# A change to a kernel

A Trainium2 kernel in Tile. Each change is traced through the code before it is run; then its result is given, and at the end why.

## The inputs

From the reference program:

~~~python
D_MODEL = 1024
BATCH = 1
SEQ = 512
DEPTH = 1
POOL_WINDOWS = (2, 4, 8, 16)
POOL_GROUPS = len(POOL_WINDOWS)
POOL_WIDTH = D_MODEL // 2
POOL_GW = POOL_WIDTH // POOL_GROUPS
N_HEADS = 16
HEAD_DIM = 64
N_KV_GROUPS = 2
HPG = N_HEADS // N_KV_GROUPS
NSA_WIDTH = N_HEADS * HEAD_DIM
KV_WIDTH = N_KV_GROUPS * HEAD_DIM
CMP_LEN = 32
CMP_STRIDE = 16
CMP_HIDDEN = 256
SEL_BLOCK = 64
N_SEL = 16
WINDOW = 512
Q_BLOCK = 64
SEL_BONUS = 1e4
NEG_INF = -1e30
ROPE_THETA = 10000.0
D_FF = 4 * D_MODEL
RMS_EPS = 1e-6
IN_SIZES = (POOL_WIDTH, NSA_WIDTH, KV_WIDTH, KV_WIDTH, KV_WIDTH, KV_WIDTH, KV_WIDTH, KV_WIDTH, 3 * N_HEADS, 2 * D_MODEL)
N_IN = sum(IN_SIZES)
IN_SPLITS = tuple(int(v) for v in np.cumsum(IN_SIZES)[:-1])
kernel_name = 'hybrid_pool_nsa_gated_trunk'
_drawn_inputs = setup_inputs
def setup_inputs(seed: int = 0) -> dict:
    key = jax.random.key(seed)
    ks = jax.random.split(key, 20)
    f32 = jnp.float32
    def nrm(k, shape, fan_in):
        return jax.random.normal(k, shape, f32) * (fan_in ** -0.5)
    return {
        'x': jax.random.normal(ks[0], (BATCH, SEQ, D_MODEL), f32),
        'norm_mix': 1.0 + 0.05 * jax.random.normal(ks[1], (DEPTH, D_MODEL), f32),
        'w_in': nrm(ks[2], (DEPTH, D_MODEL, N_IN), D_MODEL),
        'w_pool': nrm(ks[3], (DEPTH, POOL_GROUPS, POOL_GW, POOL_GW), POOL_GW),
        'pool_scale': 1.0 + 0.1 * jax.random.normal(ks[4], (DEPTH, POOL_WIDTH), f32),
        'pe_k': 0.1 * jax.random.normal(ks[5], (DEPTH, CMP_LEN, HEAD_DIM), f32),
        'pe_v': 0.1 * jax.random.normal(ks[6], (DEPTH, CMP_LEN, HEAD_DIM), f32),
        'w_ck1': nrm(ks[7], (DEPTH, CMP_LEN * HEAD_DIM, CMP_HIDDEN), CMP_LEN * HEAD_DIM),
        'w_ck2': nrm(ks[8], (DEPTH, CMP_HIDDEN, HEAD_DIM), CMP_HIDDEN),
        'w_cv1': nrm(ks[9], (DEPTH, CMP_LEN * HEAD_DIM, CMP_HIDDEN), CMP_LEN * HEAD_DIM),
        'w_cv2': nrm(ks[10], (DEPTH, CMP_HIDDEN, HEAD_DIM), CMP_HIDDEN),
        'w_proj_pool': nrm(ks[11], (DEPTH, POOL_WIDTH, D_MODEL), POOL_WIDTH),
        'w_proj_nsa': nrm(ks[12], (DEPTH, NSA_WIDTH, D_MODEL), NSA_WIDTH),
        'w_out': nrm(ks[13], (DEPTH, D_MODEL, D_MODEL), D_MODEL),
        'norm_mlp': 1.0 + 0.05 * jax.random.normal(ks[14], (DEPTH, D_MODEL), f32),
        'w_ff1': nrm(ks[15], (DEPTH, D_MODEL, D_FF), D_MODEL),
        'w_ff2': nrm(ks[16], (DEPTH, D_FF, D_MODEL), D_FF),
        'norm_final': 1.0 + 0.05 * jax.random.normal(ks[17], (D_MODEL,), f32),
    }
def setup_inputs(seed=0):
    import zlib
    import numpy as np
    out = dict(_drawn_inputs(seed))
    spreads = {}
    factors = {'pe_k': 8.0, 'pe_v': 3.605}
    for name, (base, spread) in spreads.items():
        noise = np.random.default_rng([zlib.crc32(name.encode()), seed]).standard_normal(out[name].shape)
        drawn = base * np.exp(spread * noise) if base else spread * noise
        out[name] = __import__('jax').numpy.asarray(drawn.astype(out[name].dtype))
    for name, factor in factors.items():
        out[name] = (out[name] * factor).astype(out[name].dtype)
    return out
~~~

## The kernel

This version passes the check below. Parts that the changes do not touch are left out, as marked.

~~~python
from collections import deque
from contextlib import ExitStack
import numpy as np
import concourse.bacc as bacc
import concourse.bass as bass
import concourse.tile as tile
from concourse import mybir
from concourse._compat import with_exitstack
from concourse.bass_utils import run_bass_kernel_spmd
from concourse.masks import make_identity
F32 = mybir.dt.float32
FR = mybir.dt.float32r
AF = mybir.ActivationFunctionType
ALU = mybir.AluOpType
AX = mybir.AxisListType
D = 1024
S = 512
DFF = 4096
NH = 16
NPAIR = NH // 2
DH = 64
NT = S // 128
BIG = 1e30
EPS = 1e-6
C_COS, C_SIN, C_MASK, C_COSC, C_SINC, C_RC, C_VAL, C_CM = 0, 512, 1024, 1536, 1568, 1600, 1616, 1620
N_CST = 1620 + 128
def shape_constants():
# ... lines 28 to 31 left out
    def tables(pos):
        ang = (inv[p % (DH // 2)][:, None] * pos.astype(np.float32)[None, :]).astype(np.float32)
        return np.cos(ang).astype(np.float32), (np.sin(ang).astype(np.float32) * sign)
# ... lines 35 to 38 left out
    c[:, C_COSC:C_COSC + 32], c[:, C_SINC:C_SINC + 32] = -cc / 8, -sc / 8
    c[:, C_RC:C_RC + 16] = 1.0 / np.arange(1, 17, dtype=np.float32)[None, :]
    tok = np.arange(NT)[None, :] * 128 + p[:, None]
    c[:, C_VAL:C_VAL + NT] = tok >= 31
# ... lines 43 to 47 left out
def trunk(ctx: ExitStack, tc: tile.TileContext, A, out):
    nc = tc.nc
    PE, ACT, DVE, POOL = nc.tensor, nc.scalar, nc.vector, nc.gpsimd
    PSUM = bass.MemoryType.PSUM
    def pool(name, **kw):
        return tc.tile_pool(name=name, bufs=1, reuse_waits="tile", **kw)
# ... lines 54 to 58 left out
    w_f1, w_f2 = A["w_ff1"][0], A["w_ff2"][0]
    cp = ctx.enter_context(pool("const"))
    wp = ctx.enter_context(pool("weights"))
    ctx.enter_context(tc.manual_schedule())
    ident = cp.tile([128, 128], F32, name="ident")
    eps_t = cp.tile([128, 1], F32, name="eps_t")
    R1 = cp.tile([128, 8, S], FR, name="R1")
    R2 = cp.tile([128, 8, S], FR, name="R2")
    MA = cp.tile([128, 8, S], F32, name="MA")
    GB = cp.tile([128, 8, S], F32, name="GB")
    GBf = GB.rearrange("p j t -> p (j t)")
    WL = []
    RAW = 4
    def add_w(key, ap):
        WL.append((key, ap))
    def cols(w, c0, n=128):
        return w[:, c0:c0 + n].rearrange("(k p) c -> p k c", p=128)
    def add_cols(key, w, c0):
        add_w(key, [(cols(w, c0), 0)])
    def add_rows(key, w, r0, c0):
        add_w(key, [(w[r0:r0 + 256, c0:c0 + 512].rearrange("(k p) c -> p k c", p=128), 0)])
    def add_key(k):
        i = int(k[-1]) if k[-1].isdigit() else None
        if k in IN_COLS:
            add_cols(k, w_in, IN_COLS[k])
# ... lines 84 to 86 left out
        elif k[0] == "V":
            k0, k1 = ((0, 3), (3, 6), (6, 8))[i]
            wv = w_in[k0 * 128:k1 * 128, :].rearrange("(k p) c -> p k c", p=128)
            add_w(k, [(wv[:, :, 1920:2048], 0), (wv[:, :, 2176:2352], 128)])
        elif k == "wpool":
            add_w(k, [(w_pool.rearrange("g c d -> c g d"), 0)])
        elif k[:2] == "pp":
            add_w(k, [(w_pp[:, 256 * i:256 * i + 256].rearrange("(k p) c -> p k c", p=128), 0)])
        else:
            c0 = {"u": 0, "q": 512, "ga": 2352, "gb": 3376}[k[:-1]]
            add_cols(k, w_in, c0 + 128 * i)
    IN_COLS = {"ck": 1536, "cv": 1664, "ks": 1792, "kw": 2048}
    P1 = ["ck", "ks", "u0", "wk0", "kw", "wk1", "u1", "wk2", "q0", "wk3", "cv", "u2", "wv0", "q1", "wv1", "u3", "wv2",
          "q2", "wv3", "V0", "V1", "V2", "wpool"] + [f"ga{j}" for j in range(8)] + [f"pp{j}" for j in range(4)]
    FILL2 = ["q3", "gb0", "q4", "gb1", "q5", "gb2", "q6", "gb3", "q7", "gb4", "gb5", "gb6", "gb7"]
    AFTER = 2
    for k in P1 + FILL2:
        add_key(k)
    for j in range(8):
        add_cols(f"pn{j}", w_pn, 128 * j)
    for h in range(2):
        for i in range(4):
            add_rows(f"wo{h}{i}", w_o, 256 * i, 512 * h)
# ... lines 110 to 118 left out
    def emit_load():
        i = st["load"]
        if i >= len(WL):
            return
        st["load"] += 1
        key, segs = WL[i]
        a = segs[0][0].shape[1]
        b = sum(s.shape[2] for s, _ in segs)
        assert a * b <= 1024
        t = wp.tile([128, 1024], F32, tag="raw", bufs=RAW, name=f"raw{i}")
        v = t[:, :a * b].rearrange("p (a b) -> p a b", a=a)
        for s, o in segs:
            nc.sync.dma_start(v[:, :, o:o + s.shape[2]], s)
        raws[i] = (t, a, b)
    part = {}
    def emit_prep_half():
        if "h" not in part:
            i = st["prep"]
            if i >= len(WL):
                return
            while st["load"] <= i:
                emit_load()
            if WL[i][0] in dest:
                h, l = dest[WL[i][0]][:2]
            else:
                h = wp.tile([128, 1024], FR, tag="wh", bufs=2, name=f"wh{i}")
                l = wp.tile([128, 1024], FR, tag="wl", bufs=2, name=f"wl{i}")
            part.update(h=h, l=l, half=0)
        i, h, l = st["prep"], part["h"], part["l"]
        t, a, b = raws[i]
        n = a * b
        cut = (a // 2) * b
        sl = slice(0, cut) if part["half"] == 0 else slice(cut, n)
        if sl.stop > sl.start:
            ACT.activation(h[:, sl], t[:, sl], AF.Copy)
            DVE.tensor_tensor(l[:, sl], t[:, sl], h[:, sl].bitcast(F32), op=ALU.subtract)
        if part["half"] == 0:
            part["half"] = 1
            return
        part.clear()
        st["prep"] += 1
        raws.pop(i)
        emit_load()
        hls[i] = (h[:, :n].rearrange("p (a b) -> p a b", a=a), l[:, :n].rearrange("p (a b) -> p a b", a=a))
    def ahead():
        i = st["prep"]
        if i >= len(WL) or i > st["use"] + 3:
            return
        place = dest.get(WL[i][0], (None, None, "ring"))[2]
        if any(dest.get(WL[j][0], (None, None, "ring"))[2] == place for j in range(st["use"], i)):
            return
        emit_prep_half()
    def use(key):
        i = st["use"]
        st["use"] += 1
        assert WL[i][0] == key, (WL[i][0], key)
        while st["prep"] <= i:
            emit_prep_half()
        return hls.pop(i)
    def mms(ps, prods, first=True, last=True):
        n = len(prods)
        for j, (a, b) in enumerate(prods):
            PE.matmul(ps, a, b, start=first and j == 0, stop=last and j == n - 1, skip_group_check=True)
    def split_products(aH, aL, bH, bL):
        return [(aH, bH), (aH, bL), (aL, bH)]
    def pieces(ps, prods, k=4):
        n = len(prods)
        step = (n + k - 1) // k
        for s in range(0, n, step):
            e = min(n, s + step)
            mms(ps, prods[s:e], first=s == 0, last=e == n)
            ahead()
            yield
    side = deque()
    def step_side():
        for _ in range(len(side)):
            g = side.popleft()
            try:
                next(g)
                side.append(g)
            except StopIteration:
                pass
    def drain_side():
        while side:
            step_side()
    def run(gen):
        for _ in gen:
            step_side()
    hT = (R1, R2)
    def fm_products(wH, wL, xT, sub=0, nk=8, tok=slice(0, S)):
        prods = []
        for k in range(nk):
            prods += split_products(wH[:, k, 128 * sub:128 * sub + 128], wL[:, k, 128 * sub:128 * sub + 128],
                                    xT[0][:, k, tok], xT[1][:, k, tok])
        return prods
    def fm_halves(keys, psp, posts, tag, xT):
        ws, ps = [], []
        for h in range(2):
            tok = slice(256 * h, 256 * h + 256)
            for i, k in enumerate(keys):
                if h == 0:
                    ws.append(use(k))
                    ps.append(psp.tile([128, S], F32, tag=tag[0], bufs=tag[1], name="psF"))
                prods = fm_products(ws[i][0], ws[i][1], xT, tok=tok)
                for j, (a, b) in enumerate(prods):
                    PE.matmul(ps[i][:, tok], a, b, start=h == 0 and j == 0, stop=h == 1 and j == len(prods) - 1,
                              skip_group_check=True)
                    if j % 12 == 11:
                        ahead()
                        step_side()
                if h == 1:
                    r = posts[i](ps[i])
                    if r is not None:
                        side.append(r)
                yield
    def fm(key, psp, post, xT=hT, sub=0, nk=8):
        wH, wL = use(key) if isinstance(key, str) else key
        ps = psp.tile([128, S], F32, tag="F", bufs=2, name="psF")
        yield from pieces(ps, fm_products(wH, wL, xT, sub, nk))
        r = post(ps)
        if r is not None:
            side.append(r)
    def bcast(v, n):
        return bass.AP(tensor=v.tensor, offset=v.offset, ap=[[0, 128], [1, n]])
    POOL.memset(eps_t, EPS)
    tick = cp.tile([128, 1], F32, name="tick")
    ACT.activation(tick, eps_t, AF.Sqrt)
    op = ctx.enter_context(pool("op"))
    oT = op.tile([128, 8, S], F32, name="oT")
    oTf = oT.rearrange("p j t -> p (j t)")
    at = ExitStack()
    ap = at.enter_context(pool("att"))
    cst = ap.tile([128, N_CST], F32, name="cst")
    KH = [ap.tile([128, 4, 2, 128], FR, name=f"KH{g}") for g in range(2)]
    KL = [ap.tile([128, 4, 2, 128], FR, name=f"KL{g}") for g in range(2)]
    VV = ap.tile([128, 4, 2, 2, 128], FR, name="VV")
    GT = ap.tile([128, NT, 48], F32, name="GT")
    KC = [ap.tile([128, 64], FR, name=f"KC{g}") for g in range(2)]
    VC = [[ap.tile([128, 128], FR, name=f"VC{g}{o}") for o in range(2)] for g in range(2)]
    PC = ap.tile([128, NT, 128], F32, name="PC")
    rows = oTf[0:36, 2080:2208]
    w2 = {kv: oTf[:, 2208 + 128 * i:2336 + 128 * i].rearrange("p (k c) -> p k c", k=2) for i, kv in enumerate("kv")}
    e1 = ExitStack()
    ps1 = e1.enter_context(pool("ps1", space=PSUM))
    c0 = ExitStack()
    p0 = c0.enter_context(pool("p0"))
    grow = p0.tile([1, D], F32, name="grow")
    ones = p0.tile([1, 128], F32, name="ones")
    gB = p0.tile([128, D], F32, name="gB0")
    xt = [p0.tile([128, D], F32, name=f"x{i}") for i in range(NT)]
    nc.sync.dma_start(xt[0], x_d[0:128, :])
    ACT.dma_start(xt[1], x_d[128:256, :])
    nc.sync.dma_start(grow, A["norm_mix"])
    emit_load()
    nc.sync.dma_start(xt[2], x_d[256:384, :])
    ACT.dma_start(xt[3], x_d[384:512, :])
    emit_load()
    nc.sync.dma_start(rows[0:16, :], A["pe_k"][0].rearrange("(j a) d -> j (a d)", a=2))
    nc.sync.dma_start(rows[16:32, :], A["pe_v"][0].rearrange("(j a) d -> j (a d)", a=2))
    nc.sync.dma_start(rows[32:36, :], A["pool_scale"][0].rearrange("(g c) -> g c", c=128))
    emit_load()
    emit_load()
    nc.sync.dma_start(cst, A["cst"])
    for kv in "kv":
        nc.sync.dma_start(w2[kv], A[f"w_c{kv}2"][0].rearrange("(k p) c -> p k c", p=128))
    make_identity(nc, ident)
    POOL.memset(ones, 1.0)
    psg = [ps1.tile([128, 512], F32, tag="M", bufs=2, name="psM") for _ in range(2)]
    for h in range(2):
        PE.matmul(psg[h], ones, grow[:, 512 * h:512 * h + 512], start=True, stop=True)
        ACT.activation(gB[:, 512 * h:512 * h + 512], psg[h], AF.Copy)
    rr = [p0.tile([128, 3], F32, name=f"r{i}") for i in range(NT)]
    trs = {}
    def sums0(i):
        junk = p0.tile([128, D], F32, tag="junk", bufs=1, name="junk")
        ACT.activation(junk, xt[i], AF.Square, accum_out=rr[i][:, 0:1])
        ACT.activation(rr[i][:, 1:2], rr[i][:, 0:1], AF.Sqrt, bias=eps_t, scale=1.0 / D)
        DVE.reciprocal(rr[i][:, 2:3], rr[i][:, 1:2])
        eng = DVE
        for h in range(2):
            c = slice(512 * h, 512 * h + 512)
            eng.scalar_tensor_tensor(xt[i][:, c], xt[i][:, c], rr[i][:, 2:3], gB[:, c], op0=ALU.mult, op1=ALU.mult)
    def turn0(i):
        trs[i] = []
        for a in range(2):
            pt = ps1.tile([128, 4, 128], F32, tag="V", bufs=4, name="psTr")
            for k in range(4):
                PE.transpose(pt[:, k, :], xt[i][:, 512 * a + 128 * k:512 * a + 128 * k + 128], ident)
            trs[i].append(pt)
    def evac0(i):
        sl = slice(128 * i, 128 * i + 128)
        for a in range(2):
            ks = slice(4 * a, 4 * a + 4)
            ACT.activation(hT[0][:, ks, sl], trs[i][a], AF.Copy)
            DVE.tensor_tensor(hT[1][:, ks, sl], trs[i][a], hT[0][:, ks, sl].bitcast(F32), op=ALU.subtract)
    sums0(0)
    sums0(1)
# ... lines 316 to 325 left out
    emit_prep_half()
    evac0(2)
    first_posts = []
    first = fm_halves(("ck", "ks"), ps1, (lambda ps: first_posts[0](ps), lambda ps: first_posts[1](ps)), ("F", 2), hT)
    next(first)
    turn0(3)
    evac0(3)
    c0.close()
    ACT.activation(tick, eps_t, AF.Sigmoid)
    cosT, sinT = cst[:, C_COS:C_COS + S], cst[:, C_SIN:C_SIN + S]
    cmask = cst[:, C_MASK:C_MASK + S]
    POOL.memset(PC, 0.0)
    for r in VC:
        for v in r:
            POOL.memset(v.bitcast(F32), 0.0)
    scored = {"pairs": 0, "rope": 0}
    def rope(ps, scale, done, after=0):
        scored["rope"] += 1
        xr = ap.tile([128, S], F32, tag="rx", bufs=1, name="rx")
        sw = ap.tile([128, S], F32, tag="rs", bufs=1, name="rs")
        ACT.activation(xr, ps, AF.Copy, scale=scale)
        for b in range(4):
            a = b ^ 1
            nc.sync.dma_start(sw[32 * b:32 * b + 32, :], xr[32 * a:32 * a + 32, :])
        yield
        hs = [slice(0, S // 2), slice(S // 2, S)]
        for c in hs:
            POOL.tensor_tensor(xr[:, c], xr[:, c], cosT[:, c], op=ALU.mult)
            yield
        for c in hs:
            POOL.tensor_tensor(sw[:, c], sw[:, c], sinT[:, c], op=ALU.mult)
            yield
        for c in hs:
            yield
            DVE.tensor_tensor(xr[:, c], xr[:, c], sw[:, c], op=ALU.add)
        while scored["pairs"] < after:
            yield
        for _ in done(xr):
            yield
        scored["rope"] -= 1
    def k_done(br):
        def done(k):
            for g in range(2):
                src = k[64 * g:64 * g + 64, :].rearrange("p (a b) -> p a b", a=4)
                for h in range(2):
                    ACT.activation(KH[g][64 * h:64 * h + 64, :, br, :], src, AF.Copy)
                yield
                for h in range(2):
                    DVE.tensor_tensor(KL[g][64 * h:64 * h + 64, :, br, :], src,
                                      KH[g][64 * g:64 * g + 64, :, br, :].bitcast(F32), op=ALU.subtract)
        return done
    Q = {}
    def q_done(p):
        def done(q):
            t = ap.tile([128, 2, S], FR, tag="Q", bufs=3, name="Q")
            DVE.tensor_copy(t[0:64, 0, :], q[0:64, :])
            DVE.tensor_copy(t[64:128, 1, :], q[64:128, :])
            yield
            DVE.tensor_tensor(t[64:128, 0, :], q[0:64, :], t[0:64, 0, :].bitcast(F32), op=ALU.subtract)
            yield
            DVE.tensor_tensor(t[0:64, 1, :], q[64:128, :], t[64:128, 1, :].bitcast(F32), op=ALU.subtract)
            Q[p] = t
        return done
    with ExitStack() as c1:
        p1 = c1.enter_context(pool("p1"))
        w2d = p1.tile([128, 2, 2, 128], F32, name="w2d")
        for h in range(2):
            POOL.tensor_scalar(w2d[:, :, 0, 64 * h:64 * h + 64], w2["k"], 1.0, 1.0, op0=ALU.mult, op1=ALU.mult)
            for e in range(2):
                POOL.tensor_scalar(w2d[:, :, 1, 64 * h + 32 * e:64 * h + 32 * e + 32],
                                   w2["k"][:, :, 32 - 32 * e:64 - 32 * e], 1.0, 1.0, op0=ALU.mult, op1=ALU.mult)
        pec = p1.tile([128, 36], F32, name="pec")
        wkt = [p1.tile([128, 1024], FR, name=f"wkt{e}") for e in range(2)]
        for k in P1:
            if k[:2] in ("wk", "wv"):
                dest[k] = wkt + ["wkt"]
        def cmp_first(kv):
            def post(ps):
                b0 = 0 if kv == "k" else 2048
                kc = GBf[:, b0:b0 + 1024].rearrange("p (g t) -> p g t", g=2)
                for g in range(2):
                    ACT.activation(kc[0:64, g, :], ps[64 * g:64 * g + 64, :], AF.Copy)
                    ACT.activation(kc[64:128, g, 0:S - 1], ps[64 * g:64 * g + 64, 1:S], AF.Copy)
                a = GBf[:, b0 + 1024:b0 + 2048].rearrange("p (j n) -> p j n", j=16)
                POOL.memset(a[:, :, 31:64:32], 0.0)
                o = 0 if kv == "k" else 16
                for g in range(2):
                    v = bass.AP(tensor=kc.tensor, offset=kc[:, g, :].offset,
                                ap=[list(kc.ap[0]), [2, 16], [16, 31]])
                    DVE.tensor_tensor(a[:, :, 32 * g:32 * g + 31], v,
                                      pec[:, o:o + 16, None].to_broadcast([128, 16, 31]), op=ALU.add)
                t = p1.tile([128, 16, 128], FR, tag="cA", bufs=1, name="cA")
                DVE.tensor_copy(t[:, :, 0:64], a)
                DVE.tensor_tensor(t[:, :, 64:128], a, t[:, :, 0:64].bitcast(F32), op=ALU.subtract)
                cA[kv] = t
            return post
        cA = {}
        cps = {}
        def cmp_mlp1(kv, i):
            if i == 0:
                cps[kv] = ps1.tile([128, 256], F32, tag="V", bufs=4, name="psC1")
            ps = cps[kv]
            wH, wL = use(f"w{kv}{i}")
            for k in range(4):
                for w in (wH, wL):
                    PE.matmul(ps, cA[kv][:, 4 * i + k, :], w[:, k, :], start=i == 0 and k == 0 and w is wH,
                              stop=i == 3 and k == 3 and w is wL, skip_group_check=True)
            ahead()
            yield
            ahead()
            if i == 3:
                side.append(cmp_rest(kv, ps))
        def cmp_rest(kv, ps):
            t = oTf[0:64, 1056:2080].rearrange("p (a n) -> p a n", a=4)
            z, b, c = t[:, 0], t[:, 1], t[:, 2]
            ACT.activation(b, ps[64:128, :], AF.Copy)
            DVE.tensor_tensor(z, ps[0:64, :], b, op=ALU.add)
            yield
            DVE.tensor_tensor(b, z, z, op=ALU.mult)
            DVE.tensor_scalar(b, b, 0.044715, 1.0, op0=ALU.mult, op1=ALU.add)
            DVE.tensor_tensor(b, b, z, op=ALU.mult)
            ACT.activation(c, b, AF.Tanh, scale=float(np.sqrt(2.0 / np.pi).astype(np.float32)))
            yield
            DVE.scalar_tensor_tensor(b, c, 1.0, z, op0=ALU.add, op1=ALU.mult)
            yield
            yield
            yield
            pt = ps1.tile([128, 2, 64], F32, tag="M", bufs=2, name="psM")
            for i in range(2):
                PE.transpose(pt[:, i, :], b[:, 128 * i:128 * i + 128], ident[0:64, 0:64])
            gt = p1.tile([128, 2, 64], F32, tag="cg", bufs=2, name="cg")
            ACT.activation(gt, pt, AF.Copy, scale=0.5)
            yield
            yield
            pm = ps1.tile([128, 2, 64], F32, tag="M", bufs=2, name="psM")
            if kv == "k":
                for e in range(2):
                    for i in range(2):
                        PE.matmul(pm[:, e, :], w2d[:, i, e, :], gt[:, i, :], start=i == 0, stop=i == 1,
                                  skip_group_check=True)
                yield
                kk = p1.tile([128, 2, 64], F32, name="kk")
                for e, o in ((0, C_COSC), (1, C_SINC)):
                    DVE.tensor_tensor(kk[:, e, :].rearrange("p (g n) -> p g n", g=2),
                                      pm[:, e, :].rearrange("p (g n) -> p g n", g=2),
                                      cst[:, None, o:o + 32].to_broadcast([128, 2, 32]), op=ALU.mult)
                DVE.tensor_tensor(kk[:, 0, :], kk[:, 0, :], kk[:, 1, :], op=ALU.add)
                for g in range(2):
                    DVE.tensor_copy(KC[g][:, 0:32], kk[:, 0, 32 * g:32 * g + 32])
                    DVE.tensor_tensor(KC[g][:, 32:64], kk[:, 0, 32 * g:32 * g + 32], KC[g][:, 0:32].bitcast(F32),
                                      op=ALU.subtract)
            else:
                for i in range(2):
                    PE.matmul(pm[0:64, 0, :], gt[:, i, :], w2["v"][:, i, :], start=i == 0, stop=i == 1,
                              skip_group_check=True)
                yield
                for g in range(2):
                    for o in range(2):
                        r = slice(32 * o, 32 * o + 32)
                        DVE.tensor_copy(VC[g][o][r, 0:64], pm[32 * g:32 * g + 32, 0, :])
                        DVE.tensor_tensor(VC[g][o][r, 64:128], pm[32 * g:32 * g + 32, 0, :],
                                          VC[g][o][r, 0:64].bitcast(F32), op=ALU.subtract)
        wpl = [p1.tile([128, 4, 128], FR, name=f"wpl{e}") for e in range(2)]
        dest["wpool"] = [w.rearrange("p g c -> p (g c)") for w in wpl] + ["wpool"]
        yd = [p1.tile([128, 4, S], FR, name=f"yd{e}") for e in range(2)]
        def pool_mix(g):
            def post(ps):
                w = 2 << g
                u = oTf[:, 528 * (g % 2):528 * (g % 2) + 528]
                DVE.memset(u[:, 0:16], 0.0)
                ACT.activation(u[:, 16:], ps, AF.Copy)
                yield
                cur = u
                sh = 1
                while sh < w:
                    nx = GBf[:, 2560 + 528 * (sh % 3 - 1):2560 + 528 * (sh % 3)]
                    eng = DVE if sh == 1 else POOL
                    eng.tensor_tensor(nx[:, sh:], cur[:, sh:], cur[:, 0:16 + S - sh], op=ALU.add)
                    eng.tensor_copy(nx[:, 0:sh], u[:, 0:sh])
                    cur = nx
                    sh *= 2
                    yield
                d = GBf[:, 2048:2560]
                DVE.scalar_tensor_tensor(d, cur[:, 16:], 1.0 / w, u[:, 16:], op0=ALU.mult, op1=ALU.subtract)
                DVE.tensor_tensor(d[:, 0:w], cur[:, 16:16 + w], cst[:, C_RC:C_RC + w], op=ALU.mult)
                DVE.tensor_tensor(d[:, 0:w], d[:, 0:w], u[:, 16:16 + w], op=ALU.subtract)
                DVE.tensor_copy(yd[0][:, g, :], d)
                DVE.tensor_tensor(yd[1][:, g, :], d, yd[0][:, g, :].bitcast(F32), op=ALU.subtract)
            return post
        def project_v():
            psv = [ps1.tile([128, 304], F32, tag="V", bufs=4, name=f"psV{i}") for i in range(NT)]
            for i in range(3):
                wH, wL = use(f"V{i}")
                nk = wH.shape[1]
                for t in range(NT):
                    sl = slice(128 * t, 128 * t + 128)
                    prods = []
                    for k in range(nk):
                        prods += split_products(hT[0][:, 3 * i + k, sl], hT[1][:, 3 * i + k, sl], wH[:, k, :],
                                                wL[:, k, :])
                    mms(psv[t], prods, first=i == 0, last=i == 2)
                    ahead()
                    yield
            for t in range(NT):
                pv = psv[t][:, 0:256].rearrange("p (b g d) -> p b g d", b=2, g=2)
                ACT.activation(VV[:, t, :, :, 0:64], pv, AF.Copy)
                DVE.tensor_tensor(VV[:, t, :, :, 64:128], pv, VV[:, t, :, :, 0:64].bitcast(F32), op=ALU.subtract)
                ACT.activation(GT[:, t, :], psv[t][:, 256:304], AF.Sigmoid)
        def pool_out(g):
            ps = ps1.tile([128, S], F32, tag="F", bufs=2, name="psF")
            mms(ps, split_products(wpl[0][:, g, :], wpl[1][:, g, :], yd[0][:, g, :], yd[1][:, g, :]))
            sc = pec[:, 32 + g:33 + g]
            ACT.activation(yd[0][:, g, :], ps, AF.Copy, scale=sc)
            DVE.scalar_tensor_tensor(yd[1][:, g, :], ps, sc, yd[0][:, g, :].bitcast(F32), op0=ALU.mult,
                                     op1=ALU.subtract)
        first_posts += [cmp_first("k"), lambda ps: rope(ps, -0.125, k_done(0))]
        next(first)
        pr = ps1.tile([128, 36], F32, tag="M", bufs=2, name="psM")
        PE.transpose(pr, rows, ident[0:36, 0:36])
        DVE.tensor_copy(pec, pr)
        for _ in first:
            pass
        for k in P1[2:]:
            i = int(k[-1]) if k[-1].isdigit() else None
            if k == "kw":
                run(fm(k, ps1, lambda ps: rope(ps, -0.125, k_done(1))))
            elif k == "cv":
                run(fm(k, ps1, cmp_first("v")))
            elif k[0] == "w" and k != "wpool":
                run(cmp_mlp1(k[1], i))
            elif k[0] == "u":
                run(fm(k, ps1, pool_mix(i)))
            elif k[0] == "q":
                run(fm(k, ps1, lambda ps, i=i: rope(ps, 1.0, q_done(i))))
            elif k == "V0":
                run(project_v())
            elif k == "wpool":
                use(k)
            elif k[:2] == "ga":
                def post(ps, j=i):
                    ACT.activation(MA[:, j, :], ps, AF.Sigmoid)
                run(fm(k, ps1, post))
                if i < 4:
                    pool_out(i)
            elif k[:2] == "pp":
                w = use(k)
                for e in range(2):
                    def post(ps, jj=2 * i + e):
                        DVE.tensor_tensor(MA[:, jj, :], ps, MA[:, jj, :], op=ALU.mult)
                    run(fm(w, ps1, post, xT=yd, sub=e, nk=4))
        drain_side()
    e1.close()
    with ExitStack() as c2:
        p2 = c2.enter_context(pool("p2"))
        ps2 = c2.enter_context(pool("ps2", space=PSUM))
        def fill2():
            for k in FILL2:
                i = int(k[-1])
                if k[0] == "q":
                    while scored["rope"]:
                        yield True
                    post = (lambda i: lambda ps: rope(ps, 1.0, q_done(i), i - 2))(i)
                else:
                    def post(ps, i=i):
                        ACT.activation(GB[:, i, :], ps, AF.Copy)
                yield from fm(k, ps2, post)
        filler = fill2()
        fdone = [0]
        def fill(n=1):
            for _ in range(n):
                if next(filler, True):
                    return False
                fdone[0] += 1
            return True
        PTc = {}
        def cmp_scores(p):
            g = p // 4
            ps = ps2.tile([128, NT, 2, 64], F32, tag="S", bufs=3, name="psC")
            for qb in range(NT):
                for h in range(2):
                    PE.matmul(ps[:, qb, h, :], Q[p][:, h, 128 * qb:128 * qb + 128], KC[g], start=True, stop=True,
                              skip_group_check=True)
            w = p2.tile([128, NT, 2, 64], F32, tag="cw", bufs=1, name="cw")
            s8 = p2.tile([128, 3, 8], F32, tag="c8", bufs=1, name="c8")
            ACT.activation(w, ps, AF.Copy)
            cm = cst[:, C_CM:C_CM + 128].rearrange("p (q n) -> p q n", q=NT)
            wl = w[:, :, :, 0:32]
            wf = w.rearrange("p q h n -> p (q h) n")[:, :, 0:32]
            yield
            POOL.tensor_tensor(wl, wl, w[:, :, :, 32:64], op=ALU.add)
            for h in range(2):
                POOL.tensor_tensor(w[:, :, h, 0:32], w[:, :, h, 0:32], cm, op=ALU.add)
            yield
            yield
            DVE.tensor_reduce(s8[:, 0, :], wf, axis=AX.X, op=ALU.min)
            yield
            POOL.tensor_tensor(wf, wf, s8[:, 0, :, None].to_broadcast([128, 8, 32]), op=ALU.subtract)
            yield
            ACT.activation(wl, wl, AF.Exp, scale=-1.0)
            yield
            DVE.tensor_reduce(s8[:, 1, :], wf, axis=AX.X, op=ALU.add)
            DVE.reciprocal(s8[:, 2, :], s8[:, 1, :])
            r = s8[:, 2, :].rearrange("p (q h) -> p q h", q=NT)
            DVE.tensor_tensor(r, r, GT[:, :, 6 * p:6 * p + 6:3], op=ALU.mult)
            DVE.tensor_tensor(r, r, cst[:, C_VAL:C_VAL + NT, None].to_broadcast([128, NT, 2]), op=ALU.mult)
            yield
            POOL.tensor_tensor(PC[:, :, 0:64].rearrange("p q (h n) -> p q h n", h=2), wl,
                               r[:, :, :, None].to_broadcast([128, NT, 2, 32]), op=ALU.mult)
            yield
            yield
            pt = ps2.tile([128, S], F32, tag="T", bufs=2, name="psT")
            for qb in range(NT):
                PE.transpose(pt[:, 128 * qb:128 * qb + 128], PC[:, qb, :], ident)
            t = p2.tile([128, 2, S], FR, tag="pc", bufs=1, name="pc")
            ACT.activation(t[:, 0, :], pt, AF.Copy)
            DVE.tensor_tensor(t[:, 1, :], pt, t[:, 0, :].bitcast(F32), op=ALU.subtract)
            PTc[p] = t
        slots = []
        for p in range(NPAIR):
            for qb in (0, 1):
                for h in range(2):
                    slots.append((p, 0, None, qb, h))
            for br in range(2):
                for qb in (2, 3):
                    for h in range(2):
                        slots.append((p, 1, br, qb, h))
        live = {}
        PT = {}
        O = {}
        def score_pe(i):
            p, half, br, qb, h = slots[i]
            g = p // 4
            nb = qb + 1
            ps = ps2.tile([128, S], F32, tag="S", bufs=3, name="psS")
            q = Q[p][:, h, 128 * qb:128 * qb + 128]
            for K, a in ((KH[g], True), (KL[g], False)):
                if half == 0:
                    rhs, n = K[:, 0:nb, :, :], 256 * nb
                else:
                    rhs, n = K[:, 0:nb, br, :], 128 * nb
                PE.matmul(ps[:, 0:n], q, rhs, start=a, stop=not a, skip_group_check=True)
            live[i] = ps
        def blocks(i):
            p, half, br, qb, h = slots[i]
            nb = qb + 1
            if half == 0:
                return [(b, 128 * nb * b, nb) for b in range(2)]
            return [(br, 0, nb)]
        def smax(i):
            p, half, br, qb, h = slots[i]
            ps = live[i]
            sm = p2.tile([128, 3, 2], F32, tag="sm", bufs=4, name="sm")
            P = p2.tile([128, S], F32, tag="P", bufs=5, name="P")
            for e, (b, o, nb) in enumerate(blocks(i)):
                n = 128 * nb
                if half == 0:
                    s = ps[:, 0:2 * n].rearrange("p (a b c) -> p a b c", b=2, c=128)[:, :, b, :]
                else:
                    s = ps[:, 0:n].rearrange("p (a c) -> p a c", c=128)
                m = cmask[:, S - n:].rearrange("p (a c) -> p a c", c=128)
                DVE.tensor_tensor_reduce(out=s, in0=s, in1=m, scale=1.0, scalar=3e38, op0=ALU.add, op1=ALU.min,
                                         accum_out=sm[:, 0, e:e + 1])
            live[i] = (ps, sm, P)
        def expo(i):
            p, half, br, qb, h = slots[i]
            ps, sm, P = live[i]
            for e, (b, o, nb) in enumerate(blocks(i)):
                n = 128 * nb
                if half == 0:
                    s = ps[:, 0:2 * n].rearrange("p (a b c) -> p a b c", b=2, c=128)[:, :, b, :]
                else:
                    s = ps[:, 0:n].rearrange("p (a c) -> p a c", c=128)
                ACT.activation(P[:, o:o + n].rearrange("p (a c) -> p a c", c=128), s, AF.Exp,
                               bias=sm[:, 0, e:e + 1], scale=-1.0, accum_out=sm[:, 1, e:e + 1])
        def weight(i):
            p, half, br, qb, h = slots[i]
            ps, sm, P = live[i]
            head = 2 * p + h
            bl = blocks(i)
            nb_ = len(bl)
            c = 3 * head + 1 + bl[0][0]
            DVE.reciprocal(sm[:, 2, 0:nb_], sm[:, 1, 0:nb_])
            DVE.tensor_tensor(sm[:, 2, 0:nb_], sm[:, 2, 0:nb_], GT[:, qb, c:c + nb_], op=ALU.mult)
            for e, (b, o, nb) in enumerate(bl):
                n = 128 * nb
                POOL.tensor_scalar(P[:, o:o + n], P[:, o:o + n], sm[:, 2, e:e + 1], 1.0, op0=ALU.mult, op1=ALU.mult)
        def pt_tile(i):
            p, half, br, qb, h = slots[i]
            key = (p, br, qb)
            if key not in PT:
                PT[key] = [p2.tile([128, 4, 2, 128], FR, tag=f"PT{e}", bufs=3, name="PT") for e in range(2)]
            return PT[key]
        def turn_pe(i):
            p, half, br, qb, h = slots[i]
            ps, sm, P = live[i]
            n = sum(b[2] for b in blocks(i))
            pt = ps2.tile([128, S], F32, tag="T", bufs=2, name="psT")
            for j in range(n):
                PE.transpose(pt[:, 128 * j:128 * j + 128], P[:, 128 * j:128 * j + 128], ident)
            live[i] = (pt, n)
        def turn_views(i):
            h = slots[i][4]
            pt, n = live[i]
            tH, tL = pt_tile(i)
            return pt[:, 0:128 * n].rearrange("p (a c) -> p a c", c=128), tH[:, 0:n, h, :], tL[:, 0:n, h, :]
        def turn_hi(i):
            src, dH, dL = turn_views(i)
            ACT.activation(dH, src, AF.Copy)
        def turn_lo(i):
            src, dH, dL = turn_views(i)
            DVE.tensor_tensor(dL, src, dH.bitcast(F32), op=ALU.subtract)
            live.pop(i)
        def pv(i):
            p, half, br, qb, h = slots[i]
            g = p // 4
            if (p, half) not in O:
                O[p, half] = [ps2.tile([128, 2, 2, 128], F32, tag="O", bufs=1, name="psO"), 2 if half == 0 else 4]
# ... lines 743 to 757 left out
        def o_evac(p, half):
            ps = O.pop((p, half))[0]
            t = p2.tile([64, 2, 2, 128], F32, tag="ot", bufs=1, name="ot")
            ACT.activation(t, ps[64:128], AF.Copy)
            for h in range(2):
                DVE.tensor_tensor(oT[64 * h:64 * h + 64, p, 256 * half:256 * half + 256].rearrange(
                    "p (q c) -> p q c", q=2), ps[0:64, :, h, :], t[:, :, h, :], op=ALU.add)
# ... lines 765 to 771 left out
        after = deque()
        LAG, PLAG = 4, 2
# ... lines 774 to 812 left out
    OT = (p3.tile([128, 8, S], FR, name="OH"), p3.tile([128, 8, S], FR, name="OL"))
# ... lines 814 to 816 left out
    X1 = [p3.tile([128, D], F32, name=f"x1_{t}") for t in range(NT)]
    gB = p3.tile([128, D], F32, name="gB1")
    sq = p3.tile([128, NT, 8], F32, name="sq")
# ... lines 820 to 822 left out
    def bank():
        return ps3.tile([128, S], F32, tag="B", bufs=8, name="psB")
    def fm3(key, post, xT):
        wH, wL = use(key)
        ps = bank()
        for _ in pieces(ps, fm_products(wH, wL, xT)):
            step_side()
        post(ps)
    def tm3(key, half, aT, post):
        ps = [bank() for _ in range(NT)]
        for i in range(4):
            wH, wL = use(f"{key}{half}{i}")
            for t in range(NT):
# ... lines 836 to 843 left out
                step_side()
    def tm3_resident(key, half, aT, post):
        ws = [use(f"{key}{half}{i}") for i in range(4)]
        for t in range(NT):
            ps = bank()
            sl = slice(128 * t, 128 * t + 128)
            prods = []
            for k in range(8):
                wH, wL = ws[k // 2]
                prods += split_products(aT[0][:, k, sl], aT[1][:, k, sl], wH[:, k % 2, :], wL[:, k % 2, :])
            for _ in pieces(ps, prods):
                step_side()
            post(t, ps)
    def keep(keys, tiles):
        for i, k in enumerate(keys):
            dest[k] = [t.rearrange("p k c -> p (k c)")[:, 1024 * i:1024 * i + 1024] for t in tiles] + [k]
    p4 = ctx.enter_context(pool("p4"))
    def add_x(t, h, ps):
        DVE.tensor_tensor(X1[t][:, 512 * h:512 * h + 512], ps, X1[t][:, 512 * h:512 * h + 512], op=ALU.add)
    def square_sum(t, h):
        junk = p4.tile([128, 512], F32, tag="junk", bufs=1, name="junk")
        ACT.activation(junk, X1[t][:, 512 * h:512 * h + 512], AF.Square, accum_out=sq[:, t, h:h + 1])
        if h == 0:
            DVE.tensor_scalar(sq[:, t, 2:3], sq[:, t, 0:1], 1.0 / D, EPS, op0=ALU.mult, op1=ALU.add)
    def normed(t, out_t):
        ACT.activation(sq[:, t, 3:4], sq[:, t, 1:2], AF.Sqrt, bias=sq[:, t, 2:3], scale=1.0 / D)
        DVE.reciprocal(sq[:, t, 4:5], sq[:, t, 3:4])
        for h in range(2):
            c = slice(512 * h, 512 * h + 512)
            DVE.scalar_tensor_tensor(out_t[:, c], X1[t][:, c], sq[:, t, 4:5], gB[:, c], op0=ALU.mult, op1=ALU.mult)
    with ExitStack() as c3:
        q3 = c3.enter_context(pool("q3"))
        mT = (q3.tile([128, 8, S], FR, name="mH"), q3.tile([128, 8, S], FR, name="mL"))
# ... lines 877 to 881 left out
            def post(ps, j=j):
                DVE.tensor_tensor(GB[:, j, :], ps, GB[:, j, :], op=ALU.mult)
                DVE.tensor_tensor(GB[:, j, :], GB[:, j, :], MA[:, j, :], op=ALU.add)
                ACT.activation(mT[0][:, j, :], GB[:, j, :], AF.Copy)
                DVE.tensor_tensor(mT[1][:, j, :], GB[:, j, :], mT[0][:, j, :].bitcast(F32), op=ALU.subtract)
            fm3(f"pn{j}", post, OT)
        def post0(t, ps):
            add_x(t, 0, ps)
            square_sum(t, 0)
        tm3("wo", 0, mT, post0)
        def to_fm(t):
            xs = q3.tile([128, D], F32, tag="xs", bufs=1, name="xs")
# ... lines 894 to 907 left out
        def post1(t, ps):
            PS1[t] = ps
            g = to_fm(t)
            next(g)
            side.append(g)
        tm3_resident("wo", 1, mT, post1)
    a4 = ctx.enter_context(pool("a4"))
    for c in range(4):
        aT = [a4.tile([128, 8, S], FR, tag=f"a{e}", bufs=1, name="aT") for e in range(2)]
        def act_post(j, aT):
            def post(ps):
                r = p4.tile([128, S], F32, tag="r", bufs=1, name="r")
                ACT.activation(r, ps, AF.Relu)
                ACT.activation(r, r, AF.Square)
                ACT.activation(aT[0][:, j, :], r, AF.Copy)
                DVE.tensor_tensor(aT[1][:, j, :], r, aT[0][:, j, :].bitcast(F32), op=ALU.subtract)
            return post
# ... lines 925 to 935 left out
            def post0(t, ps):
                add_x(t, 0, ps)
                square_sum(t, 0)
            def post1(t, ps):
                add_x(t, 1, ps)
                square_sum(t, 1)
                o = MA[:, 2 * t:2 * t + 2, :].rearrange("p j c -> p (j c)")
                normed(t, o)
                nc.sync.dma_start(out_d[128 * t:128 * t + 128, :], o)
# ... lines 945 to 947 left out
NAMES = ["x", "norm_mix", "w_in", "w_pool", "pool_scale", "pe_k", "pe_v", "w_ck1", "w_ck2", "w_cv1", "w_cv2",
         "w_proj_pool", "w_proj_nsa", "w_out", "norm_mlp", "w_ff1", "w_ff2", "norm_final"]
def kernel(**inputs):
    arrays = {n: np.ascontiguousarray(np.asarray(inputs[n])) for n in NAMES}
    arrays["cst"] = shape_constants()
    nc = bacc.Bacc("TRN2", target_bir_lowering=False, num_devices=1)
    A = {n: nc.dram_tensor(n, v.shape, mybir.dt.from_np(v.dtype), kind="ExternalInput").ap()
         for n, v in arrays.items()}
    out = nc.dram_tensor("out_0_dram", (1, S, D), F32, kind="ExternalOutput").ap()
    with tile.TileContext(nc) as tc:
        trunk(tc, A, out)
    nc.compile()
    r = run_bass_kernel_spmd(nc, [arrays], core_ids=[0])
    return r.results[0]["out_0_dram"]
~~~

## The check

Each version is built for the chip and then run in the instruction-level simulator with its race detector on. The run must end, and the outputs must be finite and agree with the reference within bounds. A version can fail by a data race, a semaphore race, a deadlock, NaN or inf, wrong values, a read of memory that it has not written, or a refusal by the build. The simulator fills memory that was never written with NaN and refuses most reads of bytes that still belong to an earlier tile. Tile gives a tile its slot at its first write; tiles of one tag take their slots in the order in which the code first writes them, while other ready work may be reordered; a deadlock over slots is found when the kernel is built. The race detector takes semaphore waits and drains, with what follows from them, as order. Queue order serves between TensorE's matmuls and transposes, except in the row-tile case below; on another engine it does not order a compute instruction's write after an earlier compute instruction's read, whatever the distance. It also counts as data races, when nothing orders them, two engines on one PSUM bank and 32-partition quadrant, reads included; two matmuls from different row tiles of one tiling mode into one bank and quadrant; and two Pool instructions in which different Q7 cores both read or both write the same 16 partitions, the cores being counted from each operand's start partition. A wait on an engine's compute instruction covers its earlier compute instructions. Most reads of SBUF or PSUM bytes last written under another tensor's name are refused, padding included.

## Change 1, to the kernel above

~~~diff
--- before.py
+++ after.py
@@ -131,6 +131,7 @@
             nc.sync.dma_start(v[:, :, o:o + s.shape[2]], s)
         raws[i] = (t, a, b)
     part = {}
+    mode = {"pool": False}
     def emit_prep_half():
         if "h" not in part:
             i = st["prep"]
@@ -151,7 +152,8 @@
         sl = slice(0, cut) if part["half"] == 0 else slice(cut, n)
         if sl.stop > sl.start:
             ACT.activation(h[:, sl], t[:, sl], AF.Copy)
-            DVE.tensor_tensor(l[:, sl], t[:, sl], h[:, sl].bitcast(F32), op=ALU.subtract)
+            eng = POOL if part["half"] and mode["pool"] else DVE
+            eng.tensor_tensor(l[:, sl], t[:, sl], h[:, sl].bitcast(F32), op=ALU.subtract)
         if part["half"] == 0:
             part["half"] = 1
             return
@@ -266,9 +268,9 @@
     ones = p0.tile([1, 128], F32, name="ones")
     gB = p0.tile([128, D], F32, name="gB0")
     xt = [p0.tile([128, D], F32, name=f"x{i}") for i in range(NT)]
+    nc.sync.dma_start(grow, A["norm_mix"])
     nc.sync.dma_start(xt[0], x_d[0:128, :])
     ACT.dma_start(xt[1], x_d[128:256, :])
-    nc.sync.dma_start(grow, A["norm_mix"])
     emit_load()
     nc.sync.dma_start(xt[2], x_d[256:384, :])
     ACT.dma_start(xt[3], x_d[384:512, :])
@@ -286,7 +288,7 @@
     psg = [ps1.tile([128, 512], F32, tag="M", bufs=2, name="psM") for _ in range(2)]
     for h in range(2):
         PE.matmul(psg[h], ones, grow[:, 512 * h:512 * h + 512], start=True, stop=True)
-        ACT.activation(gB[:, 512 * h:512 * h + 512], psg[h], AF.Copy)
+        DVE.tensor_copy(gB[:, 512 * h:512 * h + 512], psg[h])
     rr = [p0.tile([128, 3], F32, name=f"r{i}") for i in range(NT)]
     trs = {}
     def sums0(i):
@@ -332,6 +334,7 @@
     evac0(3)
     c0.close()
     ACT.activation(tick, eps_t, AF.Sigmoid)
+    mode["pool"] = True
     cosT, sinT = cst[:, C_COS:C_COS + S], cst[:, C_SIN:C_SIN + S]
     cmask = cst[:, C_MASK:C_MASK + S]
     POOL.memset(PC, 0.0)
@@ -366,20 +369,21 @@
     def k_done(br):
         def done(k):
             for g in range(2):
-                src = k[64 * g:64 * g + 64, :].rearrange("p (a b) -> p a b", a=4)
+                r = [slice(64 * h, 64 * h + 64) for h in range(2)]
+                src = k[r[g], :].rearrange("p (a b) -> p a b", a=4)
                 for h in range(2):
-                    ACT.activation(KH[g][64 * h:64 * h + 64, :, br, :], src, AF.Copy)
+                    ACT.activation(KH[g][r[h], :, br, :], src, AF.Copy)
                 yield
-                for h in range(2):
-                    DVE.tensor_tensor(KL[g][64 * h:64 * h + 64, :, br, :], src,
-                                      KH[g][64 * g:64 * g + 64, :, br, :].bitcast(F32), op=ALU.subtract)
+                DVE.tensor_tensor(KL[g][r[g], :, br, :], src, KH[g][r[g], :, br, :].bitcast(F32), op=ALU.subtract)
+                yield
+                ACT.activation(KL[g][r[1 - g], :, br, :], KL[g][r[g], :, br, :].bitcast(F32), AF.Copy)
         return done
     Q = {}
     def q_done(p):
         def done(q):
             t = ap.tile([128, 2, S], FR, tag="Q", bufs=3, name="Q")
-            DVE.tensor_copy(t[0:64, 0, :], q[0:64, :])
-            DVE.tensor_copy(t[64:128, 1, :], q[64:128, :])
+            ACT.activation(t[0:64, 0, :], q[0:64, :], AF.Copy)
+            ACT.activation(t[64:128, 1, :], q[64:128, :], AF.Copy)
             yield
             DVE.tensor_tensor(t[64:128, 0, :], q[0:64, :], t[0:64, 0, :].bitcast(F32), op=ALU.subtract)
             yield
@@ -401,12 +405,11 @@
                 dest[k] = wkt + ["wkt"]
         def cmp_first(kv):
             def post(ps):
-                b0 = 0 if kv == "k" else 2048
-                kc = GBf[:, b0:b0 + 1024].rearrange("p (g t) -> p g t", g=2)
+                kc = GBf[:, 0:1024].rearrange("p (g t) -> p g t", g=2)
                 for g in range(2):
                     ACT.activation(kc[0:64, g, :], ps[64 * g:64 * g + 64, :], AF.Copy)
                     ACT.activation(kc[64:128, g, 0:S - 1], ps[64 * g:64 * g + 64, 1:S], AF.Copy)
-                a = GBf[:, b0 + 1024:b0 + 2048].rearrange("p (j n) -> p j n", j=16)
+                a = GBf[:, 1024:2048].rearrange("p (j n) -> p j n", j=16)
                 POOL.memset(a[:, :, 31:64:32], 0.0)
                 o = 0 if kv == "k" else 16
                 for g in range(2):
@@ -445,6 +448,7 @@
             DVE.tensor_scalar(b, b, 0.044715, 1.0, op0=ALU.mult, op1=ALU.add)
             DVE.tensor_tensor(b, b, z, op=ALU.mult)
             ACT.activation(c, b, AF.Tanh, scale=float(np.sqrt(2.0 / np.pi).astype(np.float32)))
+            yield
             yield
             DVE.scalar_tensor_tensor(b, c, 1.0, z, op0=ALU.add, op1=ALU.mult)
             yield
@@ -487,6 +491,8 @@
                                           VC[g][o][r, 0:64].bitcast(F32), op=ALU.subtract)
         wpl = [p1.tile([128, 4, 128], FR, name=f"wpl{e}") for e in range(2)]
         dest["wpool"] = [w.rearrange("p g c -> p (g c)") for w in wpl] + ["wpool"]
+        POOL.memset(GBf[:, 2560:2576], 0.0)
+        POOL.memset(GBf[:, 3088:3104], 0.0)
         yd = [p1.tile([128, 4, S], FR, name=f"yd{e}") for e in range(2)]
         def pool_mix(g):
             def post(ps):
@@ -499,18 +505,17 @@
                 sh = 1
                 while sh < w:
                     nx = GBf[:, 2560 + 528 * (sh % 3 - 1):2560 + 528 * (sh % 3)]
-                    eng = DVE if sh == 1 else POOL
-                    eng.tensor_tensor(nx[:, sh:], cur[:, sh:], cur[:, 0:16 + S - sh], op=ALU.add)
-                    eng.tensor_copy(nx[:, 0:sh], u[:, 0:sh])
+                    POOL.tensor_tensor(nx[:, sh:], cur[:, sh:], cur[:, 0:16 + S - sh], op=ALU.add)
                     cur = nx
                     sh *= 2
                     yield
                 d = GBf[:, 2048:2560]
                 DVE.scalar_tensor_tensor(d, cur[:, 16:], 1.0 / w, u[:, 16:], op0=ALU.mult, op1=ALU.subtract)
-                DVE.tensor_tensor(d[:, 0:w], cur[:, 16:16 + w], cst[:, C_RC:C_RC + w], op=ALU.mult)
-                DVE.tensor_tensor(d[:, 0:w], d[:, 0:w], u[:, 16:16 + w], op=ALU.subtract)
-                DVE.tensor_copy(yd[0][:, g, :], d)
-                DVE.tensor_tensor(yd[1][:, g, :], d, yd[0][:, g, :].bitcast(F32), op=ALU.subtract)
+                yield
+                POOL.tensor_tensor(d[:, 0:w], cur[:, 16:16 + w], cst[:, C_RC:C_RC + w], op=ALU.mult)
+                POOL.tensor_tensor(d[:, 0:w], d[:, 0:w], u[:, 16:16 + w], op=ALU.subtract)
+                ACT.activation(yd[0][:, g, :], d, AF.Copy)
+                POOL.tensor_tensor(yd[1][:, g, :], d, yd[0][:, g, :].bitcast(F32), op=ALU.subtract)
             return post
         def project_v():
             psv = [ps1.tile([128, 304], F32, tag="V", bufs=4, name=f"psV{i}") for i in range(NT)]
~~~

### Trace

1. Hunks in order.
 - `mode`, and `eng = POOL if part["half"] and mode["pool"] else DVE`: the second-half residual of a weight (raw tile, `wh`/`wl` or `dest` tiles) moves to GpSimd after `c0.close()`.
 - The `grow` DMA moves first on the sync queue.
 - The `gB` evacuation from `psg` (tag M) moves from ScalarE to VectorE.
 - `k_done`: one subtract per group, then a ScalarE copy of KL into the other 64 partitions, with more yields. It reads `k`, the tile of tag `rx`.
 - `q_done`: two copies go to ScalarE.
 - `cmp_first`: both kinds use `GBf[:, 0:2048]`.
 - `cmp_rest`: one more yield.
 - `pool_mix`: zero pads in `GBf` at 2560 and 3088 are set once, engines move, one yield is added.

2. Weight residual on GpSimd. `l`, `t` and `h` are SBUF tiles starting at partition 0, so PSUM is not involved and every Q7 core keeps its own 16 partitions. The Trainium skill bars GpSimd only from PSUM for such elementwise work. `raws.pop(i)` drops a Python reference; the access is already recorded on the raw tile. Nothing wrong is met here.

3. DMA order and `gB`. `grow`, `xt[0]` and `xt[1]` are separate tiles and the matmul reads `grow` after its recorded write. VectorE may read PSUM, one PSUM input, with an fp32 SBUF output. Closed.

4. `k_done` values. For g=0, `KL[0][0:64] = src - KH[0][0:64]`, all at partitions 0:64. The copy then fills 64:128. For g=1 the subtract is at 64:128 and the copy fills 0:64. The old code put the same residual into both halves. The values agree.

5. `k_done` timing. Is the last read of `k` still emitted before the next `rope` writes its own `rx` tile? The tag has one slot: `xr = ap.tile([128, S], F32, tag="rx", bufs=1, name="rx")`, and the first write of the new tile is `ACT.activation(xr, ps, AF.Copy, scale=scale)`, in the generator's first `next`.

 Count the `next` calls of the `ks` rope:
 - 1: copy and swap DMAs.
 - 2, 3: cosine halves.
 - 4, 5: sine halves.
 - 6: the bare yield inside the add loop.
 - 7: first add.
 - 8: second add, then `done` to its first yield (KH[0]).

 Old from there: 9 is the KL[0] subtracts and the KH[1] copies; 10 is the KL[1] subtracts and the end. New: 9 is the KL[0] subtract; 10 is the KL[0] copy and the KH[1] copies, which read `src`; 11 is the KL[1] subtract, which reads `src`; 12 is the last copy and the end. The last read of `rx` moves from `next` 10 to `next` 11.

6. Steps available between the two key ropes. `first` appends the `ks` rope after its last product; the caller is `for _ in first: pass`, so no `step_side` follows. P1 continues with `u0, wk0, kw, wk1`.
 - `u0`: `pieces` has 24 products, step 6, four yields, each followed by `step_side` in `run`: steps 1 to 4.
 - `wk0`: `cmp_mlp1` has one yield: step 5.
 - `kw`: four yields: steps 6 to 9. Its post then appends the `kw` rope at the deque's end.
 - `wk1`: its one yield is step 10. `step_side` goes left to right, so the `ks` rope runs first, then the `kw` rope performs its first `next`.

 In the old version the `ks` rope finishes in step 10, just ahead of the new tile's first write. In the new version step 10 stops at the yield after the KH[1] copies. The `kw` rope then emits its ScalarE write to a new `rx` tile while the old tile still has a reader to come: `DVE.tensor_tensor(KL[g][r[g], :, br, :], src, ...)` for g=1, emitted in step 11, the first yield of `u1`.

7. Can anything resolve that? The only slot becomes free when every accessor of the old tile is done, the step-11 subtract among them. So the ScalarE write for `kw` waits on that VectorE subtract. After step 10, `cmp_mlp1` resumes with `ahead()`, and `u1` has its own `pieces` and `ahead()` before its first yield. When these prepare a weight they emit `ACT.activation(h[:, sl], ...)` behind the blocked ScalarE write, and a residual on VectorE that needs it for each first half. The body also runs under `ctx.enter_context(tc.manual_schedule())`, whose name points to emission order being kept. The Trainium skill states ScalarE and VectorE queues are strict FIFO, so a later instruction cannot pass a blocked one. The write needs a release from the VectorE subtract, which is queued behind such a residual, and that residual needs a ScalarE copy behind the write: a slot cycle, which the builder finds. It does not depend on runtime timing, only on the count above.

8. Later ropes. `kw` to `q0`: `wk1` 1, `u1` 4, `wk2` 1, `q0` 4 make 10 steps; the next, in `wk3`, lets the `kw` rope do `next` 11 before the `q0` rope starts. That pair just fits. Query ropes in `fill2` wait for `scored["rope"]` to reach zero. The fault belongs to the first pair.

9. `q_done`: `q` is SBUF, ScalarE writes FR, and the later reads of `t` are recorded. Same values.

10. `cmp_first` and the pads. The `v` pass no longer covers 2048 to 4096, so the pads at 2560:2576 and 3088:3104 stay as set during this phase. For w=16 the shifts 1, 2, 4, 8 write buffers A, B, A, B from column `sh`; A[0:4] and B[0:8] are zero from the memset and from sums of zeros in `u[:, 0:16]`. The values hold. The `k` pass has finished emitting its reads before `v` rewrites 0:2048.

11. `pool_mix` overlap. For g=2 there are six `next` calls, and `wv0`, `q1`, `wv1`, `u3` give ten steps before the next generator is appended. The shared `nx` and `d` buffers are therefore not interleaved. The extra yield in `cmp_rest` only delays the read of `c`.

12. Weighing. Arithmetic, engines and pads hold. The forecast rests on the one-slot tag `rx`: the `kw` rope's first write comes at step 10, the `ks` rope's last read at step 11. The build should report a deadlock over that slot. A lesser possibility is that a reordering scheduler slips the subtract ahead and the kernel survives, or that the late read is refused as one of a replaced tile.

Verdict before the run: it deadlocks (chance of passing: 6 in 100).

### Result

The version deadlocked.

~~~text
DeadlockException: Deadlock detected!
Tile rx_505 (needed by I-507, InstActivation from kernel.py::349) is waiting for a slot of tag 'rx' (without tag= or offset=, a tile's tag is its name) of pool 'att' (bufs=1); all of that tag's slots are held by rx_398.
If the tiles on a line above must be live at the same time, raise bufs= for their tag or give some of them another tag.
  line 962, in kernel: with tile.TileContext(nc) as tc:
~~~

## Trying a fix

Steps 5 to 7 found this fault. The waiting `rx_505` is the `kw` rope's `xr`, first written by I-507, a ScalarE copy; `rx_398`, from the `ks` rope, holds the single slot. The repair brings the last read of `src` back to call 10: the yield added after the subtract goes.

~~~diff
--- before.py
+++ after.py
@@ -376,5 +376,4 @@
                 yield
                 DVE.tensor_tensor(KL[g][r[g], :, br, :], src, KH[g][r[g], :, br, :].bitcast(F32), op=ALU.subtract)
-                yield
                 ACT.activation(KL[g][r[1 - g], :, br, :], KL[g][r[g], :, br, :].bitcast(F32), AF.Copy)
         return done
~~~

The `ks` rope now emits `KL[0]`, its copy and the `KH[1]` copies in call 9, and the last read of `src` in call 10. The deque serves it before `kw` in step 10, so the old `rx` tile is finished before the new write. The `kw` to `q0` pair also has ten steps. No space is added. The remaining risk is a second fault in the moved pool arithmetic or the left-out lines, which the build error would have hidden. Chance of passing: 90 in 100.

The patched version passed the check.

The run confirms that moving the last read of `src` back to call 10 lets the build finish, and the check finds no second fault behind the deadlock; the patched version was not run on a chip. It cures the fault and gives up only the pause between each `KL` subtract and its copy. More queued work between `ks` and `kw` in `P1` could also give the missing step. No hunk was tested alone.

## Why change 1 failed

The stated check supplies the rule: a tile takes its slot at its first write, and a slot whose holder can never be released is a deadlock found at build. Before the change, the left-to-right order of `side` protected these lines with nothing to spare: in the same step, the `ks` rope emitted its last read just before the `kw` rope emitted its first write.

On a chip. The build stops while the instructions are being ordered, so no program exists and nothing reaches a chip.

The trace in hindsight. The forecast was right. Steps 5 and 6 decided it, and the recount agrees. Step 7 leaned in part on the name of `manual_schedule` and on engine FIFO; the message shows that the build ended with the slot still held, so step 12's escape by reordering is settled against. Its other alternative, a late read refused, did not occur either. The patched version keeps the new `q_done`, the pads and the GpSimd residual that steps 2, 9 and 10 closed, and the single subtract with its copy from step 4, and meets the check with them.

To carry over. When a change can move the last use of a tile later, as an added `yield` does, or the first write of a later tile of its tag earlier, recount the steps of both. With `bufs=n`, ask whether all n of the tag's slots are still held at the first write of a later tile; for one slot, compare the tile's last use with the first write of the next tile.
